# Zero matmuls added to fill TensorE waits, with widened PSUM tiles and a new interleave in `lins`

A Trainium2 kernel in Tile, reviewed for correctness before it was run.

## The reference

~~~python
import jax, jax.numpy as jnp
from jax import lax
import numpy as np
D_MODEL = 1024
BATCH = 1
SEQ = 256
DEPTH = 2
N_A_LAYERS = DEPTH // 2
N_B_LAYERS = DEPTH - N_A_LAYERS
LRU_WIDTH = D_MODEL
LRU_HEADS = 8
LRU_BLOCK = LRU_WIDTH // LRU_HEADS
CONV_WIDTH = 4
LRU_C = 8.0
ATTN_HEADS = 16
ATTN_HEAD_DIM = 64
ATTN_WIDTH = ATTN_HEADS * ATTN_HEAD_DIM
Q_BLOCK = 128
PEER_HEADS = 8
PEER_NKEYS = 128
PEER_EXPERTS = PEER_NKEYS * PEER_NKEYS
PEER_TOPK = 16
PEER_QDIM = 256
PEER_HALF = PEER_QDIM // 2
PEER_CHUNK = 128
PLE_DIM = 256
EPS = 1e-6
kernel_name = 'yoco_rglru_stickbreak_peer'
def rms_norm(x, g):
    xf = x.astype(jnp.float32)
    y = xf * lax.rsqrt(jnp.mean(xf * xf, axis=-1, keepdims=True) + EPS)
    return (y * g.astype(jnp.float32)).astype(x.dtype)
def rglru_block(h, w_in, conv_w, conv_b, w_r, w_i, b_r, b_i, lam, w_out):
    B, S, _ = h.shape
    proj = h @ w_in
    y_branch, x_branch = jnp.split(proj, 2, axis=-1)
    xc = lax.conv_general_dilated(x_branch, conv_w[:, None, :], window_strides=(1,),
                                  padding=((CONV_WIDTH - 1, 0),),
                                  dimension_numbers=('NWC', 'WIO', 'NWC'),
                                  feature_group_count=LRU_WIDTH) + conv_b
    xb = xc.reshape(B, S, LRU_HEADS, LRU_BLOCK)
    r = jax.nn.sigmoid(jnp.einsum('bshi,hij->bshj', xb, w_r).reshape(B, S, LRU_WIDTH).astype(jnp.float32)
                       + b_r.astype(jnp.float32))
    ig = jax.nn.sigmoid(jnp.einsum('bshi,hij->bshj', xb, w_i).reshape(B, S, LRU_WIDTH).astype(jnp.float32)
                        + b_i.astype(jnp.float32))
    log_a = -LRU_C * r * jax.nn.softplus(-lam.astype(jnp.float32))
    a = jnp.exp(log_a)
    u = jnp.sqrt(-jnp.expm1(2.0 * log_a)) * ig * xc.astype(jnp.float32)
    def combine(left, right):
        a1, b1 = left
        a2, b2 = right
        return a1 * a2, a2 * b1 + b2
    _, hseq = lax.associative_scan(combine, (a, u), axis=1)
    gated = (jax.nn.gelu(y_branch.astype(jnp.float32)) * hseq).astype(h.dtype)
    return gated @ w_out
def stick_breaking_attention(q, k, v):
    S = q.shape[1]
    scale = ATTN_HEAD_DIM ** -0.5
    outs = []
    for blk in range(S // Q_BLOCK):
        q0 = blk * Q_BLOCK
        end = q0 + Q_BLOCK
        qb = q[:, q0:end].astype(jnp.float32)
        kb = k[:, :end].astype(jnp.float32)
        z = jnp.einsum('bqhd,bkhd->bhqk', qb, kb) * scale
        t_pos = q0 + jnp.arange(Q_BLOCK)[:, None]
        s_pos = jnp.arange(end)[None, :]
        causal = s_pos < t_pos
        lbeta = jax.nn.log_sigmoid(z)
        l1m = jnp.where(causal, lbeta - z, 0.0)
        rc = lax.cumsum(l1m, axis=3, reverse=True)
        A = jnp.where(causal, jnp.exp(lbeta + rc - l1m), 0.0)
        outs.append(jnp.einsum('bhqk,bkhd->bqhd', A, v[:, :end].astype(jnp.float32)))
    return jnp.concatenate(outs, axis=1).astype(v.dtype)
def peer_ffn(h, w_q, sub_keys, u_tab, v_tab):
    B, S, D = h.shape
    T = B * S
    xt = h.reshape(T, D)
    q = (xt @ w_q).reshape(T, PEER_HEADS, 2, PEER_HALF).astype(jnp.float32)
    s = jnp.einsum('thpd,hpnd->thpn', q, sub_keys.astype(jnp.float32))
    sv, si = lax.top_k(s, PEER_TOPK)
    cand = sv[:, :, 0, :, None] + sv[:, :, 1, None, :]
    cv, ci = lax.top_k(cand.reshape(T, PEER_HEADS, PEER_TOPK * PEER_TOPK), PEER_TOPK)
    i1 = jnp.take_along_axis(si[:, :, 0], ci // PEER_TOPK, axis=-1)
    i2 = jnp.take_along_axis(si[:, :, 1], ci % PEER_TOPK, axis=-1)
    eidx = (i1 * PEER_NKEYS + i2).reshape(T, PEER_HEADS * PEER_TOPK)
    gates = jax.nn.softmax(cv, axis=-1).reshape(T, PEER_HEADS * PEER_TOPK)
    n_chunks = T // PEER_CHUNK
    def chunk_fn(args):
        xc, ic, gc = args
        uc = jnp.take(u_tab, ic, axis=0)
        vc = jnp.take(v_tab, ic, axis=0)
        act = jax.nn.gelu(jnp.einsum('cd,ckd->ck', xc, uc).astype(jnp.float32))
        return jnp.einsum('ck,ckd->cd', (gc * act).astype(vc.dtype), vc)
    out = lax.map(chunk_fn, (xt.reshape(n_chunks, PEER_CHUNK, D),
                             eidx.reshape(n_chunks, PEER_CHUNK, PEER_HEADS * PEER_TOPK),
                             gates.reshape(n_chunks, PEER_CHUNK, PEER_HEADS * PEER_TOPK)))
    return out.reshape(B, S, D).astype(h.dtype)
def per_layer_embed(h, p_i, g, w_gate, w_proj):
    gate = jax.nn.sigmoid((rms_norm(h, g) @ w_gate).astype(jnp.float32))
    return h + (gate * (p_i @ w_proj).astype(jnp.float32)).astype(h.dtype)
def setup_inputs(seed: int = 0) -> dict:
    key = jax.random.key(seed)
    ks = jax.random.split(key, 28)
    nrm = jax.random.normal
    f32 = jnp.float32
    a8 = jax.random.uniform(ks[9], (N_A_LAYERS, LRU_WIDTH), f32, 0.9, 0.999)
    a0 = a8 ** (1.0 / LRU_C)
    return {
        'x': nrm(ks[0], (BATCH, SEQ, D_MODEL), f32),
        'p': nrm(ks[1], (DEPTH, BATCH, SEQ, PLE_DIM), f32),
        'norm_mix': 1.0 + 0.02 * nrm(ks[2], (DEPTH, D_MODEL), f32),
        'a_w_in': nrm(ks[3], (N_A_LAYERS, D_MODEL, 2 * LRU_WIDTH), f32) * D_MODEL ** -0.5,
        'a_conv_w': nrm(ks[4], (N_A_LAYERS, CONV_WIDTH, LRU_WIDTH), f32) * CONV_WIDTH ** -0.5,
        'a_conv_b': 0.02 * nrm(ks[5], (N_A_LAYERS, LRU_WIDTH), f32),
        'a_w_r': nrm(ks[6], (N_A_LAYERS, LRU_HEADS, LRU_BLOCK, LRU_BLOCK), f32) * LRU_BLOCK ** -0.5,
        'a_w_i': nrm(ks[7], (N_A_LAYERS, LRU_HEADS, LRU_BLOCK, LRU_BLOCK), f32) * LRU_BLOCK ** -0.5,
        'a_b_r': 0.02 * nrm(ks[8], (N_A_LAYERS, LRU_WIDTH), f32),
        'a_b_i': 0.02 * nrm(ks[10], (N_A_LAYERS, LRU_WIDTH), f32),
        'a_lambda': jnp.log(a0) - jnp.log1p(-a0),
        'a_w_out': nrm(ks[11], (N_A_LAYERS, LRU_WIDTH, D_MODEL), f32) * LRU_WIDTH ** -0.5,
        'kv_norm': 1.0 + 0.02 * nrm(ks[12], (D_MODEL,), f32),
        'w_kv': nrm(ks[13], (D_MODEL, 2 * ATTN_WIDTH), f32) * D_MODEL ** -0.5,
        'b_w_q': nrm(ks[14], (N_B_LAYERS, D_MODEL, ATTN_WIDTH), f32) * D_MODEL ** -0.5,
        'b_w_o': nrm(ks[15], (N_B_LAYERS, ATTN_WIDTH, D_MODEL), f32) * ATTN_WIDTH ** -0.5,
        'norm_ffn': 1.0 + 0.02 * nrm(ks[16], (DEPTH, D_MODEL), f32),
        'peer_w_q': nrm(ks[17], (DEPTH, D_MODEL, PEER_HEADS * PEER_QDIM), f32) * D_MODEL ** -0.5,
        'peer_sub_keys': nrm(ks[18], (DEPTH, PEER_HEADS, 2, PEER_NKEYS, PEER_HALF), f32) * PEER_HALF ** -0.5,
        'peer_u': nrm(ks[19], (DEPTH, PEER_EXPERTS, D_MODEL), f32) * D_MODEL ** -0.5,
        'peer_v': nrm(ks[20], (DEPTH, PEER_EXPERTS, D_MODEL), f32) * (PEER_HEADS * PEER_TOPK) ** -0.5,
        'norm_ple': 1.0 + 0.02 * nrm(ks[21], (DEPTH, D_MODEL), f32),
        'ple_w_gate': nrm(ks[22], (DEPTH, D_MODEL, D_MODEL), f32) * D_MODEL ** -0.5,
        'ple_w_proj': nrm(ks[23], (DEPTH, PLE_DIM, D_MODEL), f32) * PLE_DIM ** -0.5,
        'final_norm': 1.0 + 0.02 * nrm(ks[24], (D_MODEL,), f32),
    }
def reference(x, p, norm_mix, a_w_in, a_conv_w, a_conv_b, a_w_r, a_w_i, a_b_r, a_b_i, a_lambda,
              a_w_out, kv_norm, w_kv, b_w_q, b_w_o, norm_ffn, peer_w_q, peer_sub_keys, peer_u,
              peer_v, norm_ple, ple_w_gate, ple_w_proj, final_norm):
    B, S, _ = x.shape
    h = x
    k_shared = None
    v_shared = None
    for i in range(DEPTH):
        hn = rms_norm(h, norm_mix[i])
        if i < N_A_LAYERS:
            j = i
            h = h + rglru_block(hn, a_w_in[j], a_conv_w[j], a_conv_b[j], a_w_r[j], a_w_i[j],
                                a_b_r[j], a_b_i[j], a_lambda[j], a_w_out[j])
        else:
            j = i - N_A_LAYERS
            if i == N_A_LAYERS:
                kvp = rms_norm(h, kv_norm) @ w_kv
                k_flat, v_flat = jnp.split(kvp, 2, axis=-1)
                k_shared = k_flat.reshape(B, S, ATTN_HEADS, ATTN_HEAD_DIM)
                v_shared = v_flat.reshape(B, S, ATTN_HEADS, ATTN_HEAD_DIM)
            q = (hn @ b_w_q[j]).reshape(B, S, ATTN_HEADS, ATTN_HEAD_DIM)
            o = stick_breaking_attention(q, k_shared, v_shared).reshape(B, S, ATTN_WIDTH)
            h = h + o @ b_w_o[j]
        h = h + peer_ffn(rms_norm(h, norm_ffn[i]), peer_w_q[i], peer_sub_keys[i], peer_u[i], peer_v[i])
        h = per_layer_embed(h, p[i], norm_ple[i], ple_w_gate[i], ple_w_proj[i])
    return rms_norm(h, final_norm)
_drawn_inputs = setup_inputs
def setup_inputs(seed=0):
    import zlib
    import numpy as np
    out = dict(_drawn_inputs(seed))
    spreads = {}
    factors = {'norm_mix': 5.044,
     'a_b_r': 8.0,
     'a_b_i': 8.0,
     'kv_norm': 5.493,
     'norm_ffn': 29.029,
     'norm_ple': 200.0,
     'final_norm': 23.282}
    for name, (base, spread) in spreads.items():
        noise = np.random.default_rng([zlib.crc32(name.encode()), seed]).standard_normal(out[name].shape)
        drawn = base * np.exp(spread * noise) if base else spread * noise
        out[name] = __import__('jax').numpy.asarray(drawn.astype(out[name].dtype))
    for name, factor in factors.items():
        out[name] = (out[name] * factor).astype(out[name].dtype)
    return out
~~~

## The kernel before

This version passed the check below.

~~~python
from contextlib import ExitStack
import concourse.bass as bass
import concourse.tile as tile
from concourse import mybir
from concourse._compat import with_exitstack
from concourse.masks import make_identity
F32 = mybir.dt.float32
F32R = mybir.dt.float32r
BF16 = mybir.dt.bfloat16
I32 = mybir.dt.int32
U32 = mybir.dt.uint32
AF = mybir.ActivationFunctionType
ALU = mybir.AluOpType
AX = mybir.AxisListType
PSUM = bass.MemoryType.PSUM
DRAM = bass.MemoryType.DRAM
P = 128
D = 1024
C = D // P
T = 256
DEPTH = 2
NK = 128
K = 16
HEADS = 8
TS = 128
QT = 4
NQ = (T - TS) // QT
PIECES = 16
EPS = 1e-6
LOWEST = -3.0e38
MASKED = -1.0e30
VECS = ["norm_mix0", "norm_mix1", "conv_w0", "conv_w1", "conv_w2", "conv_w3", "conv_b",
        "b_r", "b_i", "lam", "kv_norm", "norm_ffn0", "norm_ffn1", "norm_ple0", "norm_ple1",
        "final_norm"]
class Columns:
    def __init__(self, tiles):
        self.tiles = tiles
    def __getitem__(self, key):
        n = D // len(self.tiles)
        k = key[1].start // n
        return self.tiles[k][:, key[1].start - k * n:key[1].stop - k * n]
class Trunk:
    def __init__(self, ctx, tc, a):
        self.ctx, self.tc, self.nc, self.a = ctx, tc, tc.nc, a
        nc = self.nc
        self.const = ctx.enter_context(tc.tile_pool(name="const", bufs=1))
        self.hid = ctx.enter_context(tc.tile_pool(name="hid", bufs=1))
        self.raws = ctx.enter_context(tc.tile_pool(name="raws", bufs=3))
        self.halves = ctx.enter_context(tc.tile_pool(name="halves", bufs=3))
        self.small = ctx.enter_context(tc.tile_pool(name="small", bufs=1))
        self.dram = ctx.enter_context(tc.tile_pool(name="dram", bufs=1, space=DRAM))
        self.ps_acc = ctx.enter_context(tc.tile_pool(name="ps_acc", bufs=1, space=PSUM))
        self.ps_lin = ctx.enter_context(tc.tile_pool(name="ps_lin", bufs=2, space=PSUM))
        self.ps_misc = ctx.enter_context(tc.tile_pool(name="ps_misc", bufs=2, space=PSUM))
        self.n = 0
        self.lows = []
        c = self.const
        self.vec = c.tile([P, len(VECS), C], F32, name="vec")
        self.h = self.row_of(self.hid, "h")
        nc.sync.dma_start(self.vec, a["vecs"])
        self.ready = {}
        self.asked, self.cleared = [0] * DEPTH, [0] * DEPTH
        self.head = ExitStack()
        pool = self.head.enter_context(tc.tile_pool(name="head", bufs=1, side="right", reuse_waits="tile"))
        raw = [pool.tile([P, D // 2], F32, name=f"raw{k}") for k in range(2)]
        half = [self.pair(pool, [P, D // 2], f"w{k}") for k in range(2)]
        for i in range(C):
            nc.sync.dma_start(self.h[i], a["xT"][:, i])
            if i in (1, 3):
                nc.sync.dma_start(raw[i // 2], a["w_in"][C, :, i // 2 * 512:(i // 2 + 1) * 512])
        for k in range(2):
            self.split(raw[k], *half[k])
        self.ready["w_in", C] = [Columns([half[0][x], half[1][x]]) for x in range(2)]
        self.ahead("w_in", C + 1)
        self.mean = c.tile([P, 1], F32, name="mean")
        nc.vector.memset(self.mean, 1.0 / D)
        self.eps = c.tile([P, 1], F32, name="eps")
        nc.vector.memset(self.eps, EPS)
        self.least = c.tile([P, 1], F32, name="least")
        nc.vector.memset(self.least, 1.3e-35)
        self.ident = c.tile([P, P], F32, name="ident")
        make_identity(nc, self.ident)
        self.iota = c.tile([P, K], BF16, name="iota")
        nc.gpsimd.iota(self.iota, pattern=[[1, K]], base=0, channel_multiplier=0,
                       allow_small_or_imprecise_dtypes=True)
        self.pos = c.tile([P, 2], F32, name="pos")
        nc.gpsimd.iota(self.pos, pattern=[[P, 2]], base=0, channel_multiplier=1,
                       allow_small_or_imprecise_dtypes=True)
        self.ints = c.tile([P, NK], F32, name="ints")
        nc.gpsimd.iota(self.ints, pattern=[[1, NK]], base=0, channel_multiplier=0,
                       allow_small_or_imprecise_dtypes=True)
        self.zero = c.tile([P, 128], F32, name="zero")
        nc.vector.memset(self.zero, 0.0)
        self.G = [self.dram.tile([NK * NK * TS, 1], F32, name=f"G{l}") for l in range(DEPTH)]
    def row_of(self, pool, name):
        return [pool.tile([P, T], F32, name=f"{name}{i}") for i in range(C)]
    def uid(self, s):
        self.n += 1
        return f"{s}_{self.n}"
    def v(self, name, c):
        return self.vec[:, VECS.index(name), c:c + 1]
    def split(self, raw, hi, lo):
        self.copied = self.nc.scalar.copy(out=hi, in_=raw)
        self.lows.append(self.nc.vector.tensor_tensor(out=lo, in0=raw, in1=hi.bitcast(F32), op=ALU.subtract))
        return hi, lo
    def pair(self, pool, shape, tag, bufs=None):
        return [pool.tile(shape, F32R, tag=tag + k, name=self.uid(tag + k), bufs=bufs) for k in "HL"]
    def temp(self):
        return self.small.tile([P, T], F32, tag="temp", name=self.uid("temp"), bufs=2)
    def load(self, dst, src):
        with self.tc.issue_after(self.fetched.ins):
            self.nc.sync.dma_start(dst, src)
    def ahead(self, name, i, pool=None):
        self.ready[name, i] = self.fetch(name, i, pool)
    def fetch(self, name, i, pool=None):
        if (name, i) in self.ready:
            return self.ready.pop((name, i))
        raw = self.raws.tile([P, D], F32, tag="raw", name=self.uid("raw"))
        self.fetched = self.nc.sync.dma_start(raw, self.a[name][i])
        return self.split(raw, *self.pair(pool or self.halves, [P, D], "w"))
    def mm3(self, out, sH, sL, mH, mL, start, stop):
        mm = self.nc.tensor.matmul
        mm(out, lhsT=sH, rhs=mH, start=start, stop=False, skip_group_check=True)
        mm(out, lhsT=sH, rhs=mL, start=False, stop=False, skip_group_check=True)
        mm(out, lhsT=sL, rhs=mH, start=False, stop=stop, skip_group_check=True)
    def lin(self, name, i, xs, ps=None):
        wH, wL = self.fetch(name, i)
        if ps is None:
            ps = self.ps_lin.tile([P, T], F32, tag="lin", name=self.uid("lin"))
        for c in range(C):
            s = slice(c * P, (c + 1) * P)
            self.mm3(ps, wH[:, s], wL[:, s], xs[c][0], xs[c][1], c == 0, c == C - 1)
        return ps
    def lins(self, name, tiles, xs, ps=None, abreast=None):
        ps = ps or (lambda k: self.ps_lin.tile([P, T], F32, tag="lin", name=self.uid("lin")))
        n = abreast or 2
        first = [(self.fetch(name, i), ps(k)) for k, i in enumerate(tiles[:n])]
        for cs in ([c] for c in range(C)) if abreast else (range(C - 1), (C - 1,)):
            for (wH, wL), out in first:
                for c in cs:
                    s = slice(c * P, (c + 1) * P)
                    self.mm3(out, wH[:, s], wL[:, s], xs[c][0], xs[c][1], c == 0, c == C - 1)
        for _, out in first:
            yield out
        for k, i in enumerate(tiles[n:]):
            yield self.lin(name, i, xs, ps(k + n))
    def gain(self, pool, c, g, tag):
        hi, lo = self.pair(pool, [P, T], f"{tag}{c}")
        self.nc.scalar.activation(hi, self.h[c], AF.Copy, scale=self.v(g, c))
        self.lows.append(self.nc.vector.scalar_tensor_tensor(
            out=lo, in0=self.h[c], scalar=self.v(g, c), in1=hi.bitcast(F32), op0=ALU.mult, op1=ALU.subtract))
        return hi, lo
    def tally(self, pool, c, adder, tables=None):
        nc = self.nc
        if c == 0:
            self.tot = pool.tile([P, T], F32, tag="tot", name=self.uid("tot"))
        sq = pool.tile([P, T], F32, tag="sq", name=self.uid("sq"), bufs=2) if c else self.tot
        if c == C - 1:
            with self.tc.issue_after(tables.ins):
                tables = nc.scalar.preload_act_table_set("sqrt_and_others")
            with self.tc.issue_after(tables.ins):
                nc.scalar.activation(sq, self.h[c], AF.Square)
            adder = nc.vector
        else:
            nc.scalar.activation(sq, self.h[c], AF.Square)
        if c:
            adder.tensor_tensor(out=self.tot, in0=self.tot, in1=sq, op=ALU.add)
        if c < C - 1:
            return
        ps = self.ps_misc.tile([P, 512], F32, tag="misc", name=self.uid("ss"))
        for t in range(2):
            nc.tensor.matmul(ps[:, T + t:T + t + 1], lhsT=self.tot[:, t * P:(t + 1) * P], rhs=self.mean,
                             start=True, stop=True)
        r = self.small.tile([P, 2], F32, tag="r", name=self.uid("r"))
        self.sqrt = nc.scalar.activation(r, ps[:, T:T + 2], AF.Sqrt, bias=self.eps)
        nc.vector.reciprocal(r, r)
        for t in range(2):
            nc.tensor.matmul(ps[:, t * P:(t + 1) * P], lhsT=r[:, t:t + 1].to_broadcast([P, P]), rhs=self.ident,
                             start=True, stop=True)
        self.rstd = ps[:, :T], r
    def rstd_sb(self, pool):
        ps, r = self.rstd
        row = pool.tile([P, T], F32, tag="row", name=self.uid("row"))
        self.nc.scalar.copy(out=row, in_=ps)
        return row, r
    def add_h(self, c, ps):
        self.nc.vector.tensor_tensor(out=self.h[c], in0=self.h[c], in1=ps, op=ALU.add)
    def clear_some(self, l):
        self.asked[l] += 1
        if self.asked[l] % 3 and self.cleared[l] < PIECES:
            self.clear(l, self.cleared[l])
            self.cleared[l] += 1
    def clear(self, l, k):
        g = self.G[l].rearrange("(p k r f) one -> k p r (f one)", k=PIECES, p=NK, f=128)
        self.load(g[k], self.zero.unsqueeze(1).to_broadcast([P, NK * TS // PIECES // 128, 128]))
    def rglru(self):
        nc, a, tc = self.nc, self.a, self.tc
        V = nc.vector
        with ExitStack() as ph:
            pool = ph.enter_context(tc.tile_pool(name="lru", bufs=1, reuse_waits="tile"))
            gates = [pool.tile([P, 2, 2, P], F32, name=f"gates{i}") for i in range(C // 2)]
            G = nc.gpsimd
            lam = self.vec[:, VECS.index("lam"), :]
            tiny = lambda s: pool.tile([P, C], F32, name=self.uid(s))
            e, d, s, s2, acc, m = (tiny(k) for k in ("e", "d", "s", "s2", "acc", "m"))
            V.scalar_tensor_tensor(out=e, in0=lam, scalar=-1.0, in1=lam, op0=ALU.mult, op1=ALU.max)
            V.tensor_scalar(out=m, in0=lam, scalar1=-1.0, scalar2=0.0, op0=ALU.mult, op1=ALU.max)
            last = nc.scalar.activation(e, e, AF.Exp, scale=-1.0)
            xs = []
            for c in range(C):
                xs.append(self.gain(pool, c, "norm_mix0", "x"))
                self.tally(pool, c, V, last)
            row, _ = self.rstd_sb(pool)
            G.tensor_scalar(out=d, in0=e, scalar1=2.0, scalar2=None, op0=ALU.add)
            V.reciprocal(d, d)
            G.tensor_tensor(out=s, in0=e, in1=d, op=ALU.mult)
            G.tensor_tensor(out=s2, in0=s, in1=s, op=ALU.mult)
            G.tensor_scalar(out=acc, in0=s2, scalar1=1.0 / 21, scalar2=1.0 / 19, op0=ALU.mult, op1=ALU.add)
            for k in range(17, 0, -2):
                G.tensor_tensor(out=acc, in0=acc, in1=s2, op=ALU.mult)
                G.tensor_scalar(out=acc, in0=acc, scalar1=1.0 / k, scalar2=None, op0=ALU.add)
            G.tensor_tensor(out=acc, in0=acc, in1=s, op=ALU.mult)
            sp8, nsp8 = tiny("sp8"), tiny("nsp8")
            G.tensor_scalar(out=m, in0=m, scalar1=8.0, scalar2=None, op0=ALU.mult)
            G.tensor_scalar(out=acc, in0=acc, scalar1=16.0, scalar2=None, op0=ALU.mult)
            G.tensor_tensor(out=sp8, in0=acc, in1=m, op=ALU.add)
            G.tensor_scalar(out=nsp8, in0=sp8, scalar1=-1.0, scalar2=None, op0=ALU.mult)
            xc, rg, ig, av = (self.row_of(pool, k) for k in ("xc", "rg", "ig", "av"))
            spare = lambda k: self.ps_acc.tile([P, T], F32, tag=f"acc{k % 4}", name=self.uid("x"))
            lins = self.lins("w_in", range(C, 2 * C), xs, spare)
            for c in range(C):
                ps = next(lins)
                if c % 2 == 0:
                    if c + 1 < C:
                        self.ahead("w_in", C + c + 1)
                    self.load(gates[c // 2], a["w_gates"][c // 2])
                self.clear_some(0)
                o = xc[c]
                xb = pool.tile([P, T], F32, tag="xb", name=self.uid("xb"), bufs=2)
                V.tensor_tensor(out=xb, in0=ps, in1=row, op=ALU.mult)
                nc.scalar.activation(o, xb, AF.Identity, scale=self.v("conv_w3", c), bias=self.v("conv_b", c))
                for j in range(1, 4):
                    V.scalar_tensor_tensor(out=o[:, j:], in0=xb[:, :T - j], scalar=self.v(f"conv_w{3 - j}", c),
                                           in1=o[:, j:], op0=ALU.mult, op1=ALU.add)
                g = self.ps_misc.tile([P, 2, T], F32, tag="misc", name=self.uid("gate"))
                nc.tensor.matmul(g[:, 0], lhsT=gates[c // 2][:, c % 2, 0], rhs=o, start=True, stop=True)
                nc.tensor.matmul(g[:, 1], lhsT=gates[c // 2][:, c % 2, 1], rhs=o, start=True, stop=True)
                nc.scalar.activation(rg[c], g[:, 0], AF.Sigmoid, bias=self.v("b_r", c))
                last = nc.scalar.activation(ig[c], g[:, 1], AF.Sigmoid, bias=self.v("b_i", c))
            y = []
            for c in range(C):
                ps = self.lin("w_in", c, xs, self.ps_acc.tile([P, T], F32, tag=f"acc{c % 4}", name=self.uid("y")))
                self.clear_some(0)
                y.append(pool.tile([P, T], F32, name=f"y{c}"))
                V.tensor_tensor(out=y[c], in0=ps, in1=row, op=ALU.mult)
                r = rg[c]
                with tc.issue_after(last.ins):
                    nc.scalar.activation(av[c], r, AF.Exp, scale=nsp8[:, c:c + 1])
                    tanh = nc.scalar.activation(r, r, AF.Tanh, scale=sp8[:, c:c + 1])
                sq = pool.tile([P, T], F32, tag="asq", name=self.uid("asq"), bufs=2)
                G.tensor_tensor(out=sq, in0=av[c], in1=av[c], op=ALU.mult)
                V.scalar_tensor_tensor(out=r, in0=sq, scalar=1.0, in1=r, op0=ALU.add, op1=ALU.mult)
                G.tensor_tensor(out=ig[c], in0=ig[c], in1=xc[c], op=ALU.mult)
            for i in range(3):
                self.ahead("w_out", i, None if i else pool)
            for c in range(C):
                with tc.issue_after(tanh.ins):
                    sqrt = nc.scalar.activation(rg[c], rg[c], AF.Sqrt, bias=self.least)
            gs = []
            for c in range(-4, C):
                if c >= 0:
                    with tc.issue_after(sqrt.ins):
                        nc.scalar.activation(y[c], y[c], AF.Gelu_apprx_tanh)
                    V.tensor_tensor(out=y[c], in0=xc[c], in1=y[c], op=ALU.mult)
                    gs.append(self.split(y[c], *self.pair(pool, [P, T], f"g{c}")))
                k = c + 4
                if k < C:
                    (G if k >= 4 else V).tensor_tensor(out=ig[k], in0=ig[k], in1=rg[k], op=ALU.mult)
                    V.tensor_tensor_scan(out=xc[k], data0=av[k], data1=ig[k], initial=0.0,
                                         op0=ALU.mult, op1=ALU.add)
            split = self.copied
            self.head.close()
            self.before_peer()
            for c, ps in enumerate(self.lins("w_out", range(C), gs, spare, 3)):
                self.add_h(c, ps)
                self.x0.append(self.gain(self.first, c, "norm_ffn0", "x"))
                self.tally(self.first, c, G, split)
                self.clear_some(0)
            for i in range(2):
                self.ahead("w_q0", i)
    def attention(self):
        nc, a, V, tc = self.nc, self.a, self.nc.vector, self.tc
        with ExitStack() as ph:
            pool = ph.enter_context(tc.tile_pool(name="att", bufs=1, reuse_waits="tile"))
            work = ph.enter_context(tc.tile_pool(name="attw", bufs=2, reuse_waits="tile"))
            ntri = pool.tile([P, P], F32, name="ntri")
            nones = pool.tile([P, P], F32, name="nones")
            valid = pool.tile([P, P], F32, name="valid")
            hide = pool.tile([P, P], BF16, name="hide")
            identb = pool.tile([P, P], BF16, name="identb")
            make_identity(nc, identb)
            V.memset(nones, -1.0)
            nc.gpsimd.affine_select(out=ntri, in_=nones, pattern=[[-1, P]], compare_op=ALU.is_ge, fill=0.0,
                                    base=0, channel_multiplier=1)
            V.memset(valid, 1.0)
            nc.gpsimd.affine_select(out=valid, in_=valid, pattern=[[1, P]], compare_op=ALU.is_gt, fill=0.0,
                                    base=0, channel_multiplier=-1)
            V.tensor_scalar(out=hide, in0=valid, scalar1=-MASKED, scalar2=MASKED, op0=ALU.mult, op1=ALU.add)
            kT = self.row_of(pool, "kT")
            vv = pool.tile([P, 2, D], F32, name="vv")
            os = [self.pair(pool, [P, T], f"o{g}") for g in range(C)]
            xk = self.xk
            row, r = self.rstd_sb(pool)
            with tc.issue_after(self.sqrt.ins):
                tables = nc.scalar.preload_act_table_set("natural_log_exp_and_others")
            xq = []
            spare = lambda k: self.ps_acc.tile([P, T], F32, tag=f"acc{k % 4}", name=self.uid("k"))
            for c, ps in enumerate(self.lins("w_k", range(C), xk, spare)):
                self.clear_some(1)
                V.tensor_tensor(out=kT[c], in0=ps, in1=row, op=ALU.mult)
                xq.append(self.gain(pool, c, "norm_mix1", "xq"))
            acc = [self.ps_acc.tile([P, 512], F32, tag=f"acc{i}", name=self.uid("acc")) for i in range(4)]
            for c in range(C):
                wH, wL = self.fetch("w_v", c)
                self.clear_some(1)
                for i in range(4):
                    ts, ns = slice((i // 2) * P, (i // 2 + 1) * P), slice((i % 2) * 512, (i % 2 + 1) * 512)
                    self.mm3(acc[i], xk[c][0][:, ts], xk[c][1][:, ts], wH[:, ns], wL[:, ns], c == 0, c == C - 1)
            for i in range(2):
                self.ahead("w_qa", i)
            for i in range(4):
                nc.scalar.activation(vv[:, i // 2, (i % 2) * 512:(i % 2 + 1) * 512], acc[i], AF.Copy,
                                     scale=r[:, i // 2:i // 2 + 1])
            for g in range(C):
                ps = self.lin("w_qa", g, xq)
                self.clear_some(1)
                qT = work.tile([P, T], F32, tag="qT", name=self.uid("qT"))
                V.scalar_tensor_tensor(out=qT, in0=ps, scalar=0.125, in1=row, op0=ALU.mult, op1=ALU.mult)
                oT = self.temp()
                for j in range(2):
                    hs = slice(j * 64, (j + 1) * 64)
                    z = self.ps_misc.tile([P, 384], F32, tag="misc", name=self.uid("z"))
                    mm = nc.tensor.matmul
                    mm(z[:, :T], lhsT=kT[g][hs, :P], rhs=qT[hs, :], start=True, stop=False, skip_group_check=True)
                    mm(z[:, T:], lhsT=kT[g][hs, P:], rhs=qT[hs, P:], start=False, stop=False, skip_group_check=True)
                    sp = work.tile([P, 384], F32, tag="sp", name=self.uid("sp"))
                    nc.scalar.activation(sp, z, AF.Abs)
                    with tc.issue_after(tables.ins):
                        nc.scalar.activation(sp, sp, AF.Exp, scale=-1.0)
                        nc.scalar.activation(sp, sp, AF.Ln, bias=1.0)
                    V.scalar_tensor_tensor(out=sp, in0=z, scalar=0.0, in1=sp, op0=ALU.max, op1=ALU.add)
                    for b in (0, T):
                        V.tensor_tensor(out=sp[:, b:b + P], in0=sp[:, b:b + P], in1=valid, op=ALU.mult)
                    mm(z[:, :P], lhsT=identb, rhs=hide, start=False, stop=False, skip_group_check=True)
                    mm(z[:, T:], lhsT=identb, rhs=hide, start=False, stop=False, skip_group_check=True)
                    mm(z, lhsT=ntri, rhs=sp, start=False, stop=False, skip_group_check=True)
                    mm(z[:, P:T], lhsT=nones, rhs=sp[:, T:], start=False, stop=True, skip_group_check=True)
                    A = work.tile([P, 384], F32, tag="A", name=self.uid("A"))
                    exp = nc.scalar.activation(A, z, AF.Exp)
                    o = self.ps_acc.tile([P, 512], F32, tag=f"acc{j}", name=self.uid("o"))
                    cs = slice(g * P + j * 64, g * P + (j + 1) * 64)
                    mm(o[hs, :T], lhsT=vv[:, 0, cs], rhs=A[:, :T], start=True, stop=False, skip_group_check=True)
                    mm(o[hs, P:T], lhsT=vv[:, 1, cs], rhs=A[:, T:], start=False, stop=True, skip_group_check=True)
                    V.tensor_copy(out=oT[hs, :], in_=o[hs, :T])
                self.split(oT, *os[g])
            split = self.copied
            self.before_peer()
            for c, ps in enumerate(self.lins("w_o", range(C), os)):
                self.add_h(c, ps)
                self.x0.append(self.gain(self.first, c, "norm_ffn1", "x"))
                self.tally(self.first, c, nc.gpsimd, split)
                self.clear_some(1)
            for i in range(2):
                self.ahead("w_q1", i)
        self.side.close()
    def route(self, l, hd, pool, xs, r):
        nc, a, V = self.nc, self.a, self.nc.vector
        tl = lambda shape, dt, s, bufs=None: pool.tile(shape, dt, tag=s, name=self.uid(s), bufs=bufs)
        keys = tl([P, 2, NK], F32, "keys")
        self.load(keys, a[f"keys{l}"][:, 2 * hd:2 * hd + 2])
        ps_s = self.ps_acc.tile([P, 2, 2, NK], F32, tag=f"acc{hd % 4}", name=self.uid("ps_s"))
        if hd == 0:
            pss = list(self.lins(f"w_q{l}", range(2), xs))
        else:
            spare = lambda p: self.ps_acc.tile([P, T], F32, tag=f"acc{2 + p}", name=self.uid("q")) if hd == 1 else None
            pss = [self.lin(f"w_q{l}", 2 * hd + p, xs, spare(p)) for p in range(2)]
        for p in range(2):
            qT = self.small.tile([P, T], F32, tag="qT", name=self.uid("qT"), bufs=2)
            nc.scalar.copy(out=qT, in_=pss[p])
            for t in range(2):
                nc.tensor.matmul(ps_s[:, t, p], lhsT=qT[:, t * P:(t + 1) * P], rhs=keys[:, p],
                                 start=True, stop=True)
        S = ps_s
        sv, si = tl([P, 2, 2, K], F32, "sv"), tl([P, 2, 2, K], U32, "si")
        for t in range(2):
            for p in range(2):
                yield
                s, s2 = S[:, t, p], tl([P, NK], F32, "s2")
                V.max(out=sv[:, t, p, :8], in_=s)
                V.match_replace(out=s2, in_to_replace=sv[:, t, p, :8], in_values=s, imm_value=LOWEST)
                V.max(out=sv[:, t, p, 8:], in_=s2)
                V.max_index(out=si[:, t, p, :8], in_max=sv[:, t, p, :8], in_values=s)
                V.max_index(out=si[:, t, p, 8:], in_max=sv[:, t, p, 8:], in_values=s2)
        yield
        sif = tl([P, 2, 2, K], BF16, "sif")
        V.tensor_copy(out=sif, in_=si)
        cand, cand2 = tl([P, 2, 80], F32, "cand"), tl([P, 80], F32, "cand2")
        V.tensor_tensor(out=cand[:, :, :16], in0=sv[:, :, 1, :], in1=sv[:, :, 0, 0:1].to_broadcast([P, 2, 16]),
                        op=ALU.add)
        V.tensor_tensor(out=cand[:, :, 16:72].rearrange("p t (a b) -> p t a b", b=8),
                        in0=sv[:, :, 0, 1:8].unsqueeze(3).to_broadcast([P, 2, 7, 8]),
                        in1=sv[:, :, 1, 0:8].unsqueeze(2).to_broadcast([P, 2, 7, 8]), op=ALU.add)
        V.tensor_tensor(out=cand[:, :, 72:80], in0=sv[:, :, 0, 8:16],
                        in1=sv[:, :, 1, 0:1].to_broadcast([P, 2, 8]), op=ALU.add)
        cv, ci = tl([P, 2, K], F32, "cv"), tl([P, 2 * K], U32, "ci")
        for t in range(2):
            s = cand[:, t]
            V.max(out=cv[:, t, :8], in_=s)
            V.match_replace(out=cand2, in_to_replace=cv[:, t, :8], in_values=s, imm_value=LOWEST)
            V.max(out=cv[:, t, 8:], in_=cand2)
            V.max_index(out=ci[:, t * K:t * K + 8], in_max=cv[:, t, :8], in_values=s)
            V.max_index(out=ci[:, t * K + 8:(t + 1) * K], in_max=cv[:, t, 8:], in_values=cand2)
            if t == 0:
                yield
        yield
        gt, gs = tl([P, 2, K], F32, "gt"), tl([P, 2, 1], F32, "gs")
        V.tensor_tensor(out=gt, in0=cv, in1=cv[:, :, 0:1].to_broadcast([P, 2, K]), op=ALU.subtract)
        if r is not None:
            V.tensor_tensor(out=gt, in0=gt, in1=r.unsqueeze(2).to_broadcast([P, 2, K]), op=ALU.mult)
        nc.scalar.activation(gt, gt, AF.Exp)
        row, col = tl([P, 2 * K], U32, "row"), tl([P, 2 * K], U32, "col")
        V.tensor_scalar(out=row, in0=ci, scalar1=3, scalar2=None, op0=ALU.logical_shift_right)
        V.tensor_scalar(out=col, in0=ci, scalar1=7, scalar2=None, op0=ALU.bitwise_and)
        ab, tail, b8 = tl([P, 2 * K, 2], BF16, "ab"), tl([P, 2 * K], F32, "tail"), tl([P, 2 * K], F32, "b8")
        V.scalar_tensor_tensor(out=tail, in0=row, scalar=9.0, in1=col, op0=ALU.is_equal, op1=ALU.mult)
        V.tensor_scalar(out=b8, in0=row, scalar1=1.0, scalar2=8.0, op0=ALU.is_equal, op1=ALU.mult)
        V.tensor_scalar(out=ab[:, :, 0], in0=row, scalar1=-1.0, scalar2=0.0, op0=ALU.add, op1=ALU.max)
        V.tensor_tensor(out=ab[:, :, 0], in0=ab[:, :, 0], in1=tail, op=ALU.add)
        V.tensor_tensor(out=ab[:, :, 1], in0=col, in1=tail, op=ALU.subtract)
        V.tensor_tensor(out=ab[:, :, 1], in0=ab[:, :, 1], in1=b8, op=ALU.add)
        yield
        hot = tl([P, 4 * K, K], BF16, "hot")
        V.tensor_tensor(out=hot, in0=self.iota.unsqueeze(1).to_broadcast([P, 4 * K, K]),
                        in1=ab.rearrange("p k x -> p (k x)").unsqueeze(2).to_broadcast([P, 4 * K, K]),
                        op=ALU.is_equal)
        yield
        h4 = hot.rearrange("p (t k x) a -> p t k (x a)", t=2, x=2)
        V.tensor_tensor(out=h4, in0=h4,
                        in1=sif.rearrange("p t x a -> p t (x a)").unsqueeze(2).to_broadcast([P, 2, K, 2 * K]),
                        op=ALU.mult)
        yield
        ks = slice(hd * K, (hd + 1) * K)
        V.tensor_reduce(out=self.picks[:, :, ks].rearrange("p t k x -> p t (k x)"),
                        in_=hot.rearrange("p (t m) a -> p t m a", t=2), axis=AX.X, op=ALU.add)
        first, second = self.picks[:, 0, ks, 0], self.picks[:, 0, ks, 1]
        ef, ei = tl([P, K], F32, "ef"), self.places[:, ks]
        V.scalar_tensor_tensor(out=ef, in0=second, scalar=float(NK), in1=first, op0=ALU.mult, op1=ALU.add)
        V.tensor_scalar(out=ei, in0=ef, scalar1=float(TS), scalar2=self.pos[:, 0:1], op0=ALU.mult, op1=ALU.add)
        V.tensor_reduce(out=gs, in_=gt, axis=AX.X, op=ALU.add)
        V.reciprocal(gs, gs)
        V.tensor_tensor(out=self.shares[:, :, ks], in0=gt, in1=gs.to_broadcast([P, 2, K]), op=ALU.mult)
        assert self.cleared[l] == PIECES
        mates = []
        for k in range(hd * K, (hd + 1) * K):
            i = nc.gpsimd.indirect_dma_start(
                out=self.G[l][:, :], out_offset=bass.IndirectOffsetOnAxis(ap=self.places[:, k:k + 1], axis=0),
                in_=self.shares[:, 0, k:k + 1], in_offset=None, compute_op=ALU.add)
            for q in mates:
                self.tc.declare_no_dep(i.ins, q.ins, reason="a head's experts are distinct")
            mates.append(i)
        yield
    def turn_picks(self, pool):
        nc, V = self.nc, self.nc.vector
        ps = self.ps_acc.tile([P, 3, T - TS], F32, tag="acc3", name=self.uid("turn"))
        for i, src in enumerate((self.picks[:, 1, :, 0], self.picks[:, 1, :, 1], self.shares[:, 1])):
            nc.tensor.matmul(ps[:, i], lhsT=src, rhs=self.ident, start=True, stop=True)
        which = pool.tile([P, 2, T - TS], F32, name=self.uid("which"))
        gate = pool.tile([P, 2, T - TS], F32R, name=self.uid("gate"))
        nc.scalar.copy(out=which, in_=ps[:, :2])
        nc.scalar.copy(out=gate[:, 0], in_=ps[:, 2])
        V.tensor_tensor(out=gate[:, 1], in0=ps[:, 2], in1=gate[:, 0].bitcast(F32), op=ALU.subtract)
        self.which, self.gate = which, gate.bitcast(F32)
    def hots(self, pool, q):
        V = self.nc.vector
        ts = slice(q * QT, (q + 1) * QT)
        second = pool.tile([P, QT, NK], F32R, tag="second", name=self.uid("second"), bufs=2)
        V.tensor_tensor(out=second, in0=self.ints.unsqueeze(1).to_broadcast([P, QT, NK]),
                        in1=self.which[:, 1, ts].unsqueeze(2).to_broadcast([P, QT, NK]), op=ALU.is_equal)
        first = pool.tile([P, QT, 2, NK], F32R, tag="first", name=self.uid("first"), bufs=2)
        for j in range(QT):
            t = q * QT + j
            for x in range(2):
                V.tensor_scalar(out=first[:, j, x], in0=self.ints, scalar1=self.which[:, 0, t:t + 1],
                                scalar2=self.gate[:, x, t:t + 1], op0=ALU.is_equal, op1=ALU.mult)
        return second, first
    def bank_of_gates(self, q, hots, A, e):
        nc, V = self.nc, self.nc.vector
        second, first = hots
        ps = self.ps_acc.tile([P, QT, NK], F32, tag=f"acc{q % 4}", name=self.uid("gates"))
        for j in range(QT):
            for x in range(2):
                nc.tensor.matmul(ps[:, j], lhsT=second[:, j], rhs=first[:, j, x], start=j == 0 and x == 0,
                                 stop=x == 1, skip_group_check=True)
        ps = ps.rearrange("p j e -> p e j")
        ts = slice(TS + q * QT, TS + (q + 1) * QT)
        V.tensor_tensor(out=A[:, :e, ts], in0=A[:, :e, ts], in1=ps[:, :e], op=ALU.mult)
        nc.scalar.copy(out=A[:, e:, ts], in_=ps[:, e:])
    def before_peer(self):
        self.early_pool, self.first_pool = ExitStack(), ExitStack()
        self.early, self.first = (st.enter_context(self.tc.tile_pool(name=n, bufs=1, side="right", reuse_waits="tile"))
                                  for st, n in ((self.early_pool, "early"), (self.first_pool, "first")))
        self.x0 = []
    def peer(self, l):
        nc, a, V, tc = self.nc, self.a, self.nc.vector, self.tc
        NB, TAIL, NX = 4, 2, 2
        self.side = side = ExitStack()
        with ExitStack() as ph:
            ph.enter_context(self.early_pool)
            early = self.early
            with ExitStack() as up:
                pool = up.enter_context(tc.tile_pool(name="up", bufs=1, reuse_waits="tile"))
                self.picks = pool.tile([P, 2, HEADS * K, 2], F32, name=self.uid("picks"))
                self.shares = pool.tile([P, 2, HEADS * K], F32, name=self.uid("shares"))
                self.places = pool.tile([P, HEADS * K], I32, name=self.uid("places"))
                stage = up.enter_context(ExitStack())
                rt = stage.enter_context(tc.tile_pool(name="route", bufs=1, reuse_waits="tile"))
                with self.first_pool:
                    row, r = self.rstd
                    heads = [self.route(l, hd, rt, self.x0, r) for hd in range(NX)]
                    next(heads[0])
                    xs = []
                    for c in range(C):
                        x = self.temp()
                        V.scalar_tensor_tensor(out=x, in0=self.h[c], scalar=self.v(f"norm_ffn{l}", c),
                                               in1=row, op0=ALU.mult, op1=ALU.mult)
                        xs.append(self.split(x, *self.pair(pool, [P, T], f"x{c}")))
                    for hd in heads[1:]:
                        next(hd)
                acts = ph.enter_context(tc.tile_pool(name="acts", bufs=1, side="right", reuse_waits="tile"))
                A = acts.tile([P, NK, T], F32, name=self.uid("act"))
                while self.cleared[l] < PIECES:
                    self.clear_some(l)
                heads += [self.route(l, hd, rt, xs, None) for hd in range(NX, HEADS)]
                pieces = (hd for hd in heads for _ in hd)
                made, done, begun = [], 0, None
                for e in range(NK):
                    if begun is None and e >= 4:
                        for _ in range(2):
                            with tc.issue_after(self.lows[-1].ins):
                                if next(pieces, None) is None:
                                    begun = begun or e
                        if begun:
                            stage.close()
                            rt = stage.enter_context(tc.tile_pool(name="hots", bufs=1, reuse_waits="tile"))
                            with tc.issue_after(self.lows[-1].ins):
                                self.turn_picks(rt)
                    bank = self.ps_misc.tile([P, T], F32, tag="misc", name=self.uid("u")) if e % 4 > 1 else None
                    ps = self.lin(f"u{l}", e, xs, bank)
                    if begun:
                        with tc.issue_after(self.lows[-1].ins):
                            for hots in made:
                                self.bank_of_gates(NQ - 1 - done, hots, A, e)
                                done += 1
                            until = min(NQ, NQ * (e - begun + 1) // (NK - 3 - begun))
                            made = [self.hots(rt, NQ - 1 - q) for q in range(done, until)]
                    split = T - QT * done
                    if done:
                        g = rt.tile([P, T - TS], F32, tag="gelu", name=self.uid("gelu"), bufs=2)[:, :QT * done]
                        nc.scalar.activation(g, ps[:, split:], AF.Gelu_apprx_tanh)
                    gelu = nc.scalar.activation(A[:, e, :split], ps[:, :split], AF.Gelu_apprx_tanh)
                    if done:
                        V.tensor_tensor(out=A[:, e, split:], in0=g, in1=A[:, e, split:], op=ALU.mult)
                assert done == NQ
            acc = [self.ps_acc.tile([P, 2, T], F32, tag=f"acc{i}", name=self.uid("acc")) for i in range(4)]
            proj_pool = side.enter_context(tc.tile_pool(name="proj", bufs=1, reuse_waits="tile"))
            late = ph.enter_context(tc.tile_pool(name="late", bufs=3, reuse_waits="tile"))
            def gates(e):
                pool = late if e else early
                gt = pool.tile([P, NB, TS], F32, tag="gt", name=self.uid("gt"))
                self.load(gt, self.G[l].rearrange("(p e t) one -> p e (t one)", p=NK, t=TS)[:, e:e + NB])
                return gt
            ahead, tail = gates(0), []
            for e in range(NK):
                if e % NB == 0:
                    gt, ahead = ahead, gates(e + NB) if e + NB < NK else None
                gp = early if e < 2 else late
                with tc.issue_after(self.lows[-3].ins):
                    V.tensor_tensor(out=A[:, e, :TS], in0=A[:, e, :TS], in1=gt[:, e % NB], op=ALU.mult)
                wH, wL = self.split(A[:, e], *self.pair(gp, [P, T], "a", 2 if e < 2 else None))
                tail.append((e, self.fetch(f"v{l}", e), (wH, wL)))
                if NK - TAIL <= e < NK - 1:
                    continue
                for b in range(4):
                    for k, (vH, vL), (wH, wL) in tail:
                        for c in (2 * b, 2 * b + 1):
                            s = slice(c * P, (c + 1) * P)
                            self.mm3(acc[b][:, c % 2], vH[:, s], vL[:, s], wH, wL,
                                     k == 0 and c % 2 == 0, k == NK - 1)
                tail = []
        self.nextx = side.enter_context(tc.tile_pool(name="nextx", bufs=1, reuse_waits="tile"))
        self.xk, self.ys = [], []
        with ExitStack() as ph:
            pool = ph.enter_context(tc.tile_pool(name="ple", bufs=1, reuse_waits="tile"))
            proj = self.proj(l, proj_pool)
            for i in range(2):
                self.ahead(f"w_gate{l}", i)
            xs = []
            for c in range(C):
                self.add_h(c, acc[c // 2][:, c % 2])
                xs.append(self.gain(pool, c, f"norm_ple{l}", "x"))
                self.tally(pool, c, nc.gpsimd, gelu)
            row, _ = self.rstd_sb(pool)
            spare = lambda k: self.ps_acc.tile([P, T], F32, tag=f"acc{k % 4}", name=self.uid("gate"))
            lins = self.lins(f"w_gate{l}", range(C), xs, spare)
            gated = []
            helper = lambda c: V if c >= (C - 3 if l == DEPTH - 1 else C - 1) else nc.gpsimd
            for c in range(C + 1):
                if c < C:
                    g = pool.tile([P, T], F32, tag="gate", name=self.uid("gate"), bufs=3)
                    V.tensor_tensor(out=g, in0=next(lins), in1=row, op=ALU.mult)
                    sig = nc.scalar.activation(g, g, AF.Sigmoid)
                    gated.append(g)
                if c:
                    self.add_h(c - 1, gated[c - 1])
                    self.after_ple(l, c - 1)
                if c < C:
                    helper(c).tensor_tensor(out=g, in0=g, in1=proj[c], op=ALU.mult)
                if c:
                    self.tally(pool, c - 1, helper(c - 1), sig)
            if l == 0:
                for i in range(2):
                    self.ahead("w_k", i)
    def after_ple(self, l, c):
        if l == 0:
            self.xk.append(self.gain(self.nextx, c, "kv_norm", "xk"))
        else:
            y = self.nextx.tile([P, T], F32, name=f"y{c}")
            self.nc.vector.tensor_scalar(out=y, in0=self.h[c], scalar1=self.v("final_norm", c), scalar2=None,
                                         op0=ALU.mult)
            self.ys.append(y)
    def proj(self, l, pool):
        nc = self.nc
        raw = self.raws.tile([P, D], F32, tag="raw", name=self.uid("praw"))[:, :2 * T]
        self.load(raw, self.a["pT"][l])
        pH, pL = (x.rearrange("p (k t) -> p k t", k=2) for x in self.split(raw, *self.pair(pool, [P, 2 * T], "p")))
        ws = [self.fetch(f"w_proj{l}", k) for k in range(2)]
        proj = self.row_of(pool, "proj")
        for c in range(C):
            ps = self.ps_lin.tile([P, T], F32, tag="lin", name=self.uid("proj"))
            s = slice(c * P, (c + 1) * P)
            for k in range(2):
                self.mm3(ps, ws[k][0][:, s], ws[k][1][:, s], pH[:, k], pL[:, k], k == 0, k == 1)
            nc.scalar.copy(out=proj[c], in_=ps)
        return proj
    def finish(self):
        r, _ = self.rstd
        with self.tc.tile_pool(name="fin", bufs=1, reuse_waits="tile") as pool:
            for c in range(0, C, 2):
                y = pool.tile([P, 2, T], F32, name=f"y{c}")
                for k in range(2):
                    self.nc.vector.tensor_tensor(out=y[:, k], in0=self.ys[c + k], in1=r, op=ALU.mult)
                self.nc.sync.dma_start(self.a["out"][:, c:c + 2], y)
        self.side.close()
    def run(self):
        self.rglru()
        self.peer(0)
        self.attention()
        self.peer(1)
        self.finish()
@with_exitstack
def trunk(ctx, tc, a):
    Trunk(ctx, tc, a).run()
def layout(inputs):
    import numpy as np
    f = {k: np.asarray(v) for k, v in inputs.items()}
    def chunks(v):
        return v.reshape(C, P).T
    def tiles(w):
        k, n = w.shape
        t = w.reshape(k // P, P, n // P, P).transpose(2, 1, 0, 3)
        return np.ascontiguousarray(t).reshape(n // P, P, k)
    vec = {"norm_mix0": f["norm_mix"][0], "norm_mix1": f["norm_mix"][1], "conv_b": f["a_conv_b"][0],
           "b_r": f["a_b_r"][0], "b_i": f["a_b_i"][0], "lam": f["a_lambda"][0], "kv_norm": f["kv_norm"],
           "norm_ffn0": f["norm_ffn"][0], "norm_ffn1": f["norm_ffn"][1],
           "norm_ple0": f["norm_ple"][0], "norm_ple1": f["norm_ple"][1], "final_norm": f["final_norm"]}
    for j in range(4):
        vec[f"conv_w{j}"] = f["a_conv_w"][0, j]
    d = {"vecs": np.stack([chunks(vec[n]) for n in VECS], axis=1),
         "xT": f["x"][0].T.reshape(C, P, T).transpose(1, 0, 2),
         "pT": f["p"][:, 0].transpose(0, 2, 1).reshape(DEPTH, 2, P, T).transpose(0, 2, 1, 3).reshape(DEPTH, P, 2 * T),
         "w_in": tiles(f["a_w_in"][0]),
         "w_out": tiles(f["a_w_out"][0]),
         "w_gates": np.stack([f["a_w_r"][0], f["a_w_i"][0]], axis=1).reshape(C // 2, 2, 2, P, P).transpose(0, 3, 1, 2, 4),
         "w_k": tiles(f["w_kv"][:, :D]),
         "w_v": f["w_kv"][:, D:].reshape(C, P, D),
         "w_qa": tiles(f["b_w_q"][0]),
         "w_o": tiles(f["b_w_o"][0])}
    for l in range(DEPTH):
        d[f"w_q{l}"] = tiles(f["peer_w_q"][l])
        d[f"keys{l}"] = f["peer_sub_keys"][l].reshape(2 * HEADS, NK, P).transpose(2, 0, 1)
        d[f"u{l}"] = f["peer_u"][l].reshape(NK, NK, C, P).transpose(0, 3, 2, 1).reshape(NK, P, D)
        d[f"v{l}"] = f["peer_v"][l].reshape(NK, P, D)
        d[f"w_gate{l}"] = tiles(f["ple_w_gate"][l])
        d[f"w_proj{l}"] = f["ple_w_proj"][l].reshape(2, P, D)
    return {k: np.ascontiguousarray(v) for k, v in d.items()}
def kernel(**inputs):
    import numpy as np
    import concourse.bacc as bacc
    from concourse.bass_utils import run_bass_kernel_spmd
    arrays = layout(inputs)
    nc = bacc.Bacc("TRN2", target_bir_lowering=False, num_devices=1, dynamic_dma_scratch_size=4096)
    a = {k: nc.dram_tensor(k, v.shape, mybir.dt.from_np(v.dtype), kind="ExternalInput").ap()
         for k, v in arrays.items()}
    a["out"] = nc.dram_tensor("out", (P, C, T), F32, kind="ExternalOutput").ap()
    with tile.TileContext(nc) as tc:
        trunk(tc, a)
    r = run_bass_kernel_spmd(nc, [arrays], core_ids=[0])
    o = r.results[0]["out"]
    return np.ascontiguousarray(o.transpose(1, 0, 2).reshape(D, T).T).reshape(1, T, D)
~~~

## The change

The change keeps the matrix engine busy through known waits so that its clock stays at full rate when the real products arrive. `idle` issues matmuls of a zeroed bf16 tile, either into a scratch `misc` tile or into the unused upper half of an output bank, and `follow` pins them between the products with order-only edges. `lins` gains `apart` and `gaps` to place these fillers and to interleave the first outputs more finely. The early fetches of `w_out` are also moved behind the square roots on ScalarE.

~~~diff
--- before.py
+++ after.py
@@ -53,8 +53,12 @@
         self.ps_lin = ctx.enter_context(tc.tile_pool(name="ps_lin", bufs=2, space=PSUM))
         self.ps_misc = ctx.enter_context(tc.tile_pool(name="ps_misc", bufs=2, space=PSUM))
         self.n = 0
         self.lows = []
+        self.product = self.filler = None
+        self.blank = self.const.tile([P, T], BF16, name="blank")
+        nc.gpsimd.memset(self.blank, 0.0)
+        self.idle(22)
         c = self.const
         self.vec = c.tile([P, len(VECS), C], F32, name="vec")
         self.h = self.row_of(self.hid, "h")
         nc.sync.dma_start(self.vec, a["vecs"])
@@ -117,34 +121,54 @@
             return self.ready.pop((name, i))
         raw = self.raws.tile([P, D], F32, tag="raw", name=self.uid("raw"))
         self.fetched = self.nc.sync.dma_start(raw, self.a[name][i])
         return self.split(raw, *self.pair(pool or self.halves, [P, D], "w"))
+    def idle(self, n, out=None, start=True):
+        if out is None:
+            out = self.ps_misc.tile([P, T], F32, tag="misc", name=self.uid("idle"))
+        for k in range(n):
+            i = self.nc.tensor.matmul(out, lhsT=self.blank[:, :P], rhs=self.blank, start=start and k == 0,
+                                      stop=True, skip_group_check=True)
+            if self.product is not None:
+                self.follow(i, self.product)
+            self.product = self.filler = i
+    def follow(self, i, q):
+        self.tc.add_manual_dep(i.ins, q.ins.name, mybir.DependencyInfo(
+            mybir.DependencyClass.NoSync, mybir.DependencyReason.DATA), reason="in order")
     def mm3(self, out, sH, sL, mH, mL, start, stop):
         mm = self.nc.tensor.matmul
-        mm(out, lhsT=sH, rhs=mH, start=start, stop=False, skip_group_check=True)
+        i = mm(out, lhsT=sH, rhs=mH, start=start, stop=False, skip_group_check=True)
+        if self.filler is not None:
+            self.follow(i, self.filler)
+            self.filler = None
         mm(out, lhsT=sH, rhs=mL, start=False, stop=False, skip_group_check=True)
-        mm(out, lhsT=sL, rhs=mH, start=False, stop=stop, skip_group_check=True)
+        self.product = mm(out, lhsT=sL, rhs=mH, start=False, stop=stop, skip_group_check=True)
     def lin(self, name, i, xs, ps=None):
         wH, wL = self.fetch(name, i)
         if ps is None:
-            ps = self.ps_lin.tile([P, T], F32, tag="lin", name=self.uid("lin"))
+            ps = self.ps_lin.tile([P, 2 * T], F32, tag="lin", name=self.uid("lin"))[:, :T]
         for c in range(C):
             s = slice(c * P, (c + 1) * P)
             self.mm3(ps, wH[:, s], wL[:, s], xs[c][0], xs[c][1], c == 0, c == C - 1)
         return ps
-    def lins(self, name, tiles, xs, ps=None, abreast=None):
-        ps = ps or (lambda k: self.ps_lin.tile([P, T], F32, tag="lin", name=self.uid("lin")))
-        n = abreast or 2
-        first = [(self.fetch(name, i), ps(k)) for k, i in enumerate(tiles[:n])]
-        for cs in ([c] for c in range(C)) if abreast else (range(C - 1), (C - 1,)):
-            for (wH, wL), out in first:
+    def lins(self, name, tiles, xs, ps=None, abreast=2, apart=C // 2, gaps=None):
+        ps = ps or (lambda k: self.ps_lin.tile([P, 2 * T], F32, tag="lin", name=self.uid("lin")))
+        first = [(self.fetch(name, i), ps(k)) for k, i in enumerate(tiles[:abreast])]
+        gaps = gaps or {}
+        for cs in [range(apart)] + [[c] for c in range(apart, C)]:
+            for k, ((wH, wL), out) in enumerate(first):
                 for c in cs:
+                    if (k, c) in gaps:
+                        self.idle(gaps[k, c], out[:, T:], c == 0)
                     s = slice(c * P, (c + 1) * P)
-                    self.mm3(out, wH[:, s], wL[:, s], xs[c][0], xs[c][1], c == 0, c == C - 1)
+                    self.mm3(out[:, :T], wH[:, s], wL[:, s], xs[c][0], xs[c][1], c == 0, c == C - 1)
         for _, out in first:
-            yield out
-        for k, i in enumerate(tiles[n:]):
-            yield self.lin(name, i, xs, ps(k + n))
+            yield out[:, :T]
+        for k, i in enumerate(tiles[abreast:], abreast):
+            out = ps(k)
+            if k in gaps:
+                self.idle(gaps[k], out[:, T:])
+            yield self.lin(name, i, xs, out[:, :T])
     def gain(self, pool, c, g, tag):
         hi, lo = self.pair(pool, [P, T], f"{tag}{c}")
         self.nc.scalar.activation(hi, self.h[c], AF.Copy, scale=self.v(g, c))
         self.lows.append(self.nc.vector.scalar_tensor_tensor(
@@ -225,10 +249,11 @@
             G.tensor_scalar(out=acc, in0=acc, scalar1=16.0, scalar2=None, op0=ALU.mult)
             G.tensor_tensor(out=sp8, in0=acc, in1=m, op=ALU.add)
             G.tensor_scalar(out=nsp8, in0=sp8, scalar1=-1.0, scalar2=None, op0=ALU.mult)
             xc, rg, ig, av = (self.row_of(pool, k) for k in ("xc", "rg", "ig", "av"))
-            spare = lambda k: self.ps_acc.tile([P, T], F32, tag=f"acc{k % 4}", name=self.uid("x"))
-            lins = self.lins("w_in", range(C, 2 * C), xs, spare)
+            spare = lambda k: self.ps_acc.tile([P, 2 * T], F32, tag=f"acc{k % 4}", name=self.uid("x"))
+            lins = self.lins("w_in", range(C, 2 * C), xs, spare, apart=C - 1,
+                             gaps={(0, 1): 1, (0, 2): 6, 2: 8, 3: 2})
             for c in range(C):
                 ps = next(lins)
                 if c % 2 == 0:
                     if c + 1 < C:
@@ -260,13 +285,15 @@
                 sq = pool.tile([P, T], F32, tag="asq", name=self.uid("asq"), bufs=2)
                 G.tensor_tensor(out=sq, in0=av[c], in1=av[c], op=ALU.mult)
                 V.scalar_tensor_tensor(out=r, in0=sq, scalar=1.0, in1=r, op0=ALU.add, op1=ALU.mult)
                 G.tensor_tensor(out=ig[c], in0=ig[c], in1=xc[c], op=ALU.mult)
-            for i in range(3):
-                self.ahead("w_out", i, None if i else pool)
             for c in range(C):
                 with tc.issue_after(tanh.ins):
                     sqrt = nc.scalar.activation(rg[c], rg[c], AF.Sqrt, bias=self.least)
+            with tc.issue_after(sqrt.ins):
+                for i in range(3):
+                    self.ahead("w_out", i, None if i else pool)
+            self.idle(56)
             gs = []
             for c in range(-4, C):
                 if c >= 0:
                     with tc.issue_after(sqrt.ins):
@@ -280,9 +307,9 @@
                                          op0=ALU.mult, op1=ALU.add)
             split = self.copied
             self.head.close()
             self.before_peer()
-            for c, ps in enumerate(self.lins("w_out", range(C), gs, spare, 3)):
+            for c, ps in enumerate(self.lins("w_out", range(C), gs, spare, 3, 0, {(0, c): 2 for c in range(1, C)})):
                 self.add_h(c, ps)
                 self.x0.append(self.gain(self.first, c, "norm_ffn0", "x"))
                 self.tally(self.first, c, G, split)
                 self.clear_some(0)
@@ -313,10 +340,10 @@
             row, r = self.rstd_sb(pool)
             with tc.issue_after(self.sqrt.ins):
                 tables = nc.scalar.preload_act_table_set("natural_log_exp_and_others")
             xq = []
-            spare = lambda k: self.ps_acc.tile([P, T], F32, tag=f"acc{k % 4}", name=self.uid("k"))
-            for c, ps in enumerate(self.lins("w_k", range(C), xk, spare)):
+            spare = lambda k: self.ps_acc.tile([P, 2 * T], F32, tag=f"acc{k % 4}", name=self.uid("k"))
+            for c, ps in enumerate(self.lins("w_k", range(C), xk, spare, gaps={(0, c): 3 for c in (5, 6, 7)})):
                 self.clear_some(1)
                 V.tensor_tensor(out=kT[c], in0=ps, in1=row, op=ALU.mult)
                 xq.append(self.gain(pool, c, "norm_mix1", "xq"))
             acc = [self.ps_acc.tile([P, 512], F32, tag=f"acc{i}", name=self.uid("acc")) for i in range(4)]
@@ -609,9 +636,9 @@
                 self.add_h(c, acc[c // 2][:, c % 2])
                 xs.append(self.gain(pool, c, f"norm_ple{l}", "x"))
                 self.tally(pool, c, nc.gpsimd, gelu)
             row, _ = self.rstd_sb(pool)
-            spare = lambda k: self.ps_acc.tile([P, T], F32, tag=f"acc{k % 4}", name=self.uid("gate"))
+            spare = lambda k: self.ps_acc.tile([P, 2 * T], F32, tag=f"acc{k % 4}", name=self.uid("gate"))
             lins = self.lins(f"w_gate{l}", range(C), xs, spare)
             gated = []
             helper = lambda c: V if c >= (C - 3 if l == DEPTH - 1 else C - 1) else nc.gpsimd
             for c in range(C + 1):
~~~

## The check

The check is the build for the chip, then a run in the instruction-level simulator with its race detector on. The run must end, and the outputs must be finite and agree with the reference within bounds. The ways it can end:

A. it passes
B. a data race: two accesses to the same memory (SBUF, PSUM or DRAM) that nothing orders
C. a semaphore race: a wait that different increments can meet, or an increment or clear that is not ordered with a wait and can change what the wait sees
D. deadlock or hang: instructions wait on each other for ever, whether the build finds the cycle, the simulator stops, or the run times out
E. NaN or inf turns up in an output or on the way
F. wrong values: finite, but they differ from the reference by more than the check allows
G. a read of memory that was never written or still holds another tile's data, or an access out of bounds
H. the build refuses the kernel: no space, an operand or instruction that the hardware rules do not allow, or a check of the builder such as low-precision accumulation
I. the chip stops the program with an error

## The review, before the run

**Filler inside an open accumulation group.** This is the riskiest place. `self.idle(gaps[k, c], out[:, T:], c == 0)` writes columns 256 to 511 of a bank whose columns 0 to 255 hold a partial sum. The Trainium skill's PSUM page says a start flag clears the written bits of the whole 2 KiB bank, so a start here would lose the sum.
- The tuple keys are (0,1) and (0,2) for `w_in`, (0,1) to (0,7) for `w_out`, and (0,5) to (0,7) for `w_k`. None has c = 0, so every such filler runs with start False.
- The group's own start at c = 0 has cleared the bits of the upper half. The first filler overwrites with zero and later ones add zero. Columns 0 to 255 are untouched.
- The integer keys 2 and 3 use start True, but they run before `self.lin(...)` opens that bank's group with its own start.
- A `stop=True` in mid-group is harmless here, where every matmul in these banks has `skip_group_check=True`. The passing kernel already continues in a bank after a stop, in `bank_of_gates` and at k = NK-1 of the `v` products. Those places also show that the simulator clears by bank.

**Order.** The first filler follows `self.product`, each filler follows the one before, and the next `mm3` follows `self.filler`. Every edge goes from a later instruction to an earlier one in code order, so the edges cannot close a cycle among themselves or with the data dependences. All are on TensorE, where order-only edges suffice. The argument order in `add_manual_dep(i.ins, q.ins.name, ...)` puts the later instruction first, matching the edge direction of `issue_after`.

**PSUM slots.** `ps_acc` has four tags of one bank, `ps_lin` two and `ps_misc` two, which makes eight. Growing [P, T] to [P, 2*T] gives 512 fp32, still exactly one bank.
- `idle(22)` takes one `misc` slot before the first sum of squares. `idle(56)` takes one after the eight gate tiles, whose readers do not wait on it.
- These scratch tiles have no reader and are free after their last matmul.
- No filler writes a bank that VectorE or ScalarE is reading, because each precedes the last product of its group.

**SBUF space.** `blank` adds 512 bytes per partition to `const`. The peak is the `up` stage with `hots` open:
- base pools: const 2720, hid 8192, raws 12288, halves 24576, small 4128, in total 51904;
- early 6144, acts 131072, up 19968, hots 15360.

The sum is 224448. With 224 KiB less the 4096 bytes of scratch and small reserves, about 225,120 are available, so about 670 remain. It fits, but narrowly.

**Moved fetches.** `with tc.issue_after(sqrt.ins)` binds only the three ScalarE copies. The square roots need `rg`, which comes from the gates and not from `w_out`, so there is no cycle. `raws` and `halves` keep their order of use. `split = self.copied` is still taken after the last `gs` split.

**New interleave.** `apart=C - 1` reproduces the old order for `w_in`, and `apart=0` reproduces it for `w_out`. The default of 4 only alternates two separate banks more often. Each output still sums c = 0 to 7 in the same order, so the values do not change.

**Shapes and callers.** `lins` yields `out[:, :T]`, and `lin` by default returns the [:, :T] view. Users such as `ps[:, split:]` and `nc.scalar.copy(out=qT, in_=pss[p])` see 256 columns as before. Every `spare` that reaches `lins` is now 512 wide. The [P, T] PSUM tiles that remain do not go to `lins`.

**Initialisation.** `const`, `ps_misc`, `n` and `tc` exist before `self.idle(22)`. `blank` is fully zeroed by GpSimd, and the matmul's tracked read waits for it. The bf16 matmul into fp32 PSUM is already used for `identb` and `hide`.

**Races.** The upper halves are written only by TensorE and never read. The next tile in each such slot is also first written by TensorE.

The least trusted place is the in-group filler in `out[:, T:]`, followed by the roughly 670 bytes of SBUF headroom.

A 89%, B 2%, C 1%, D 3%, E 1%, F 1%, G 1%, H 2%, I 0%.
Forecast: A.

## The result

The version passed the check. It also gave the right result on a Trainium2 chip.

## Why

Two facts carry the version: the fillers never disturb a sum, and the extra order edges all point backwards in code order. No run with a part left out is shown, so the account below comes from the code and from the pass.

**Fillers inside an open group.** `self.idle(gaps[k, c], out[:, T:], c == 0)` writes columns 256 to 511 of a bank while columns 0 to 255 hold a partial sum.
- The tuple keys are (0, 1) and (0, 2) for `w_in`, (0, 1) to (0, 7) for `w_out`, and (0, 5) to (0, 7) for `w_k`. In each of them `c == 0` is False, so the filler has no start flag.
- The group's own start, on the product at c = 0, has already cleared the whole bank's written bits. A filler then stores or adds zero in columns that nobody reads.
- Passing True there would be the small slip that breaks it. In `w_out`, a start at (0, 7) would clear output 0's bits. The next product would overwrite, and only the chunk c = 7 would be left in that output. The values would be finite and wrong. This was not run.

**Fillers before a group.** `self.idle(gaps[k], out[:, T:])`, used for `w_in` at k = 2 and 3, does carry a start. It is written before `self.lin(name, i, xs, out[:, :T])`, whose first product starts the bank again. Placed between that product and the group's last one, the same call would clear the written bits of a live sum.

**Bank size.** The tiles handed to `lins` grew to `[P, 2 * T]`, which is 512 fp32 or 2 KiB, exactly one bank. The eight slots stay eight banks. `lins` yields `out[:, :T]`, so consumers still see 256 columns. A `spare` for a call with `gaps` left at `[P, T]` would have had nothing behind `out[:, T:]`.

**Order.** `self.follow(i, self.product)` ties each filler, except the very first, to the last `mm3` product or filler recorded before it, and `self.follow(i, self.filler)` ties the next product to the last filler. All of these instructions are on TensorE, so an order-only edge suffices. The later instruction is the first argument, so no edge can close a cycle with the data dependences. With the arguments swapped, a filler and the product before it in the same bank would each have had to come first (not run).

**Scratch tiles.** `idle(22)` and `idle(56)` each take one `misc` slot. No one reads them, so taking the slot waits on the accesses to its earlier tile, if there is one, and the slot comes free once the fillers are done.

**Moved fetches.** `with tc.issue_after(sqrt.ins):` puts the three ScalarE copies behind the last square root in code order. The square roots read `rg`, which does not depend on `w_out`, so no loop forms.

**Unsettled.** The pass shows that SBUF sufficed, but the roughly 670 spare bytes are a hand count that no tool message confirms. No timing is shown, so whether the fillers keep the clock up is open. The run also does not show whether the `follow` edges are needed for correct values or only for placement.

## On a chip

The simulator pass alone left open whether the hardware's written bits treat a start-free filler in the other half of a bank as the simulator does; the Trainium skill's PSUM page describes clearing per bank and quadrant, which agrees, and the result states that the chip run was right. No run shown settles whether matmuls of a zeroed tile hold the faster clock.

## The review in hindsight

The forecast was right. The deciding step was listing the `gaps` keys and finding that "None has c = 0, so every such filler runs with start False", and then handling the integer keys separately, because those do carry a start. Together these covered every filler that is written into an output bank.

One reason was too narrow. The review says that no filler writes a bank being read "because each precedes the last product of its group". The fillers of `idle(22)` and `idle(56)` belong to no group. For `idle(56)` the protection is that a `misc` slot is handed over only after the readers of its earlier tile. For `idle(22)`, the first `misc` tile in code order, there is no earlier reader. The conclusion stands.

The SBUF count was worth making: a 512-byte tile against about 1.2 KiB of remaining room is a real risk. It stays a hand count.

## What to carry to other kernels

When extra matmuls are put into a PSUM bank that holds an open sum, list every call with its start flag. On trn2 a start clears the written bits of the whole bank in the quadrants written, so disjoint columns give no protection. Check also that no filler that starts can run between the group's own start and its last product, and that a start-free filler runs after a start in that bank, the group's own or an earlier filler's, since before it the filler may add to whatever the bank holds. For a tile that is never read, count its slot, its bank and its bytes all the same.
